# A change to a kernel

A Trainium2 kernel in raw Bass. Each change is traced through the code before it is run; then its result is given, and at the end why.

## The inputs

From the reference program:

~~~python
D_MODEL = 1024
BATCH = 1
SEQ = 256
DEPTH = 2
GRID_W = 64
N_Q_HEADS = 8
N_KV_HEADS = 2
HEAD_DIM = 64
Q_BLOCK = 128
ROPE_THETA = 10000.0
ATTN_WIDTH = N_Q_HEADS * HEAD_DIM
KV_WIDTH = N_KV_HEADS * HEAD_DIM
SGU_GROUPS = 8
SGU_WIDTH = 512
SGU_GROUP_DIM = SGU_WIDTH // SGU_GROUPS
SGU_CHUNK = 128
Q_END = ATTN_WIDTH
K_END = Q_END + KV_WIDTH
V_END = K_END + KV_WIDTH
Z_END = V_END + 2 * SGU_WIDTH
GA_END = Z_END + D_MODEL
IN_COLS = GA_END + D_MODEL
N_EXPERTS = 64
TOP_K = 8
N_GROUPS = 8
TOPK_GROUPS = 4
EXPERT_FF = 256
SHARED_FF = 256
ROUTED_SCALE = 2.5
MOE_BLOCK = 128
ALPHA = (2 * DEPTH) ** 0.25
BETA = (8 * DEPTH) ** -0.25
CTX_LEN = 256
N_MIXERS = 2
N_ATT = (DEPTH + 1) // 2
N_RWKV = DEPTH // 2
ATT_Q_HEADS = D_MODEL // HEAD_DIM
ATT_KV_HEADS = ATT_Q_HEADS // 4
ATT_GROUP = ATT_Q_HEADS // ATT_KV_HEADS
WINDOW = 128
BLOCK = 128
ROPE_BASE = 10000.0
RWKV_HEADS = D_MODEL // HEAD_DIM
DECAY_LORA = 64
ICLR_LORA = 64
GATE_LORA = 128
D_FF = 4 * D_MODEL
def setup_inputs(seed=0):
    out = dict(first_inputs(seed))
    for name, value in second_inputs(seed + 1).items():
        if name != "x":
            out[name + "_2"] = value
    return out
def setup_inputs(seed=0):
    import zlib
    import numpy as np
    out = dict(_drawn_inputs(seed))
    spreads = {}
    factors = {'q_scale': 8.0,
     'k_scale': 8.0,
     'sgu_ln_g': 8.0,
     'sgu_ln_b': 8.0,
     'b_spatial': 8.0,
     'w_branch_a': 2.785,
     'att_q_gain_2': 8.0,
     'att_k_gain_2': 8.0,
     'att_sink_2': 8.0,
     'rwkv_w1_2': 5.009,
     'rwkv_w2_2': 4.826,
     'rwkv_gn_g_2': 2.769,
     'rwkv_gn_b_2': 28.036}
    for name, (base, spread) in spreads.items():
        noise = np.random.default_rng([zlib.crc32(name.encode()), seed]).standard_normal(out[name].shape)
        drawn = base * np.exp(spread * noise) if base else spread * noise
        out[name] = jnp.asarray(drawn.astype(out[name].dtype))
    for name, factor in factors.items():
        out[name] = (out[name] * factor).astype(out[name].dtype)
    return out
~~~

## The kernel

This version passes the check below. Parts that the changes do not touch are left out, as marked.

~~~python
import math
from itertools import chain, groupby
from contextlib import ExitStack
import numpy as np
import concourse.bass as bass
from concourse import mybir
from concourse.alu_op_type import AluOpType as ALU
ACT = mybir.ActivationFunctionType
F32 = mybir.dt.float32
F32R = mybir.dt.float32r
AX = mybir.AxisListType.X
ALPHA = 4.0 ** 0.25
# ... lines 13 to 57 left out
        self.tiles, self.of = tiles, {}
# ... lines 59 to 70 left out
        self.places, self.tiles, self.landed, self.of, self.at = places, tiles, landed, {}, {}
# ... lines 72 to 95 left out
    def cp(self, out, in_, key=None):
        self.act(out, in_, ACT.Copy, key)
# ... lines 98 to 102 left out
    def tt(self, out, a, b, op, key=None):
        self.e.wait_ge(*self.done.now())
        self.e.tensor_tensor(out, a, b, op).then_inc(*self.done(key))
# ... lines 106 to 120 left out
    def cp(self, out, a, key=None):
        self.e.wait_ge(*self.done.now())
        self.e.tensor_copy(out, a).then_inc(*self.done(key))
# ... lines 124 to 142 left out
    dims = [list(d) for d in a.ap]
# ... lines 144 to 148 left out
    ins = None
    for i, (a, b) in enumerate(pairs):
        ins = pe.matmul(out, a, b, start=start and i == 0, stop=stop and i == len(pairs) - 1)
    return ins
def program(nc, D, out):
    ctx = ExitStack()
    with ctx:
# ... lines 156 to 166 left out
        ident = sb("ident", 128)
# ... lines 168 to 182 left out
        psum = Banks([ctx.enter_context(nc.psum_tensor(f"ps{i}", [128, 512], F32)) for i in range(8)])
# ... lines 184 to 219 left out
        def load(sp, key, used, src, parts=None, also=()):
# ... lines 221 to 227 left out
            sp.dma_start(dst, src).then_inc(*weights.landed[i](key, 16))
# ... lines 229 to 248 left out
        def partial_dve(dve, do, n):
# ... lines 250 to 253 left out
            for k in (2 * q, 2 * q + 1):
                src = w[:, k % 2 * 1024:k % 2 * 1024 + 1024]
# ... lines 256 to 303 left out
        def later_dve(dve, do, i):
            for m in range(len(LATER_AT)):
                if LATER_AT[m] == i:
# ... lines 307 to 311 left out
                    for k in (2 * q, 2 * q + 1):
                        src = piece[:, k % 2 * 1024:k % 2 * 1024 + 1024]
# ... lines 314 to 319 left out
        def later_mods_pe(pe, i):
            for w in range(len(LATER)):
# ... lines 322 to 331 left out
                if TURNS_AT[w] == i:
# ... lines 333 to 335 left out
                    for c in range(2):
                        ins = pe.transpose(b[:, c * 128:c * 128 + 128], stage[:, w % 2 * 256 + c * 128:w % 2 * 256 + c * 128 + 128],
                                           ident[:, :])
# ... lines 339 to 354 left out
        class Pump:
# ... lines 356 to 364 left out
            def until(self, blk, l, *vs):
                todo = [n for n, p in enumerate(PIECES) if p[:2] == (blk, l) and p[2] in vs]
# ... lines 367 to 374 left out
        def pe_pump(pe):
# ... lines 376 to 385 left out
            def closes(n, blk, l, v, q):
# ... lines 387 to 390 left out
                reach(pe, *at["ident"])
                for c in range(2):
                    ins = pe.transpose(b[:, c * 128:c * 128 + 128], st[:, c * 128:c * 128 + 128], ident[:, :])
# ... lines 394 to 416 left out
        def turned_pe(pe, l, which, ready):
# ... lines 418 to 425 left out
            for t in range(2):
# ... lines 427 to 429 left out
                for k2 in range(4):
                    for kk in range(2):
                        c = kk * 256 + t * 128
                        ins = pe.transpose(psum.of["turned", l, which, k2][:, c:c + 128], xk[:, t, 2 * k2 + kk, :], ident[:, :])
# ... lines 434 to 455 left out
        def ln_rest(dve, do, key, t, g, bvec, dst, i):
            f = slice(i * 1024, i * 1024 + 1024)
# ... lines 458 to 465 left out
        def rope_dve(dve, do, key, src, tmp, nt, nh, gain, cs, sn, swap):
            ss = small[:, 64:64 + nt * nh].rearrange("p (t h) -> p t h", t=nt)
            do.tt(tmp, src, src, ALU.mult)
# ... lines 469 to 471 left out
            do.tt(src, src, bc(ss, 3, 64), ALU.mult)
            do.tt(src, src, bc(gain, 1, nt), ALU.mult)
            for t in range(2):
                s_, t_ = src[:, t], tmp[:, t]
# ... lines 476 to 510 left out
        def attend_pe(pe, pump, H, between=None):
            name = H.name
            for i in range(H.n + 2):
                psum.among = H.others(i)
                if i < H.n:
# ... lines 516 to 531 left out
                    if masked:
                        for h in (2 * i, 2 * i + 1):
                            for t in range(2):
                                o = 128 - 128 * t
                                pe.matmul(H.scores_of(h, t)[:, o:o + 128], ident[:, :], H.mask[:, t, o:o + 128], start=False,
# ... lines 537 to 540 left out
                for g in range(max(H.span(i - 1), H.span(i - 2))):
                    if g < H.span(i - 1):
                        for h in (2 * i - 2, 2 * i - 1):
# ... lines 544 to 546 left out
                            for c in range(2):
                                for t in range(2):
                                    o, kc = c * 256 + t * 128, (2 * g + c) * 128
                                    ins = pe.transpose(b[:, o:o + 128], H.weights_of(h, t)[:, kc:kc + 128], ident[:, :])
                            ins.then_inc(*made((name, "turned", h, g)))
                    if g < H.span(i - 2):
# ... lines 553 to 564 left out
                        ins.then_inc(*made((name, "values", i - 2, g)))
                if i > 1 and i % 2 == 0:
# ... lines 567 to 570 left out
                    for p in range(2):
                        for t in range(2):
                            for x in range(2):
# ... lines 574 to 576 left out
                                ins = pe.matmul(b[64 * x:64 * x + 64, p * 256 + t * 128:p * 256 + t * 128 + 128], by, ident[:, :],
# ... lines 578 to 584 left out
        def attend_dve(dve, pump, H, between=None):
            do, name = VectorSteps(dve, formed), H.name
            def turned_copy(h, g):
                if h // 2 > 1:
                    dve.wait_ge(*at[name, "values", h // 2 - 2, H.span(h // 2 - 2) - 1])
                dve.wait_ge(*at[name, "turned", h, g])
                do.cp(H.PT[h // 2 % 2][g][h % 2], psum.of[name, "turned", h, g][:, 0:512], (name, "turned out", h, g))
            for i in range(H.n + 2):
                for x in range(2):
                    h = 2 * i + x
                    two = slice(2 * h, 2 * h + 2)
# ... lines 596 to 614 left out
                if H.sinks is not None and i % 2 and i < H.n:
                    j = i // 2
                    f = slice(8 * j, 8 * j + 8)
                    do.tt(H.rest[:, f].rearrange("p (a t) -> p a t", t=2), H.low[:, f].rearrange("p (a t) -> p a t", t=2),
                          bc(H.sinks[:, 4 * j % 16:4 * j % 16 + 4], 2, 2), ALU.subtract, (name, "rest", j))
                if i > 1 and i % 2 == 0:
                    j = i // 2 - 1
                    f = slice(8 * j, 8 * j + 8)
# ... lines 623 to 627 left out
                if i > 2 and i % 2:
                    j = (i - 3) // 2
                    dve.wait_ge(*at[name, "shares out", j])
                    dve.wait_ge(*at[name, "values", i - 2, H.span(i - 2) - 1])
# ... lines 632 to 637 left out
        def attend_act(act, H):
            do, name = ScalarSteps(act, acted), H.name
            for i in range(H.n + 2):
                for x in range(2):
                    h = 2 * i + x
                    for t in range(2):
# ... lines 644 to 651 left out
                        if t == 0 and x < H.span(i - 1):
                            hh = 2 * i - 1
                            if i > 2:
                                act.wait_ge(*at[name, "values", i - 3, H.span(i - 3) - 1])
# ... lines 656 to 658 left out
                if H.sinks is not None and i % 2 and i < H.n:
                    j = i // 2
                    f = slice(8 * j, 8 * j + 8)
# ... lines 662 to 669 left out
        def ended(eng, name, *others):
            for other in others:
                eng.wait_ge(*at["end", name, other])
# ... lines 673 to 695 left out
        M = MixerMemory()
# ... lines 697 to 702 left out
        def mixer_pool(pool, l):
# ... lines 704 to 708 left out
            for dst, src in ((M.gain, D["qk_gain"][l].partition_broadcast(128)), (M.tabs, D["rope1"]),
# ... lines 710 to 713 left out
                pool.dma_start(dst, src).then_inc(*tables["mixer"](("mixer", l), 16) if dst is M.ws else tables["mixer"](None, 16))
# ... lines 715 to 740 left out
        def mixer_pe(pe, pump, l):
            reach(pe, *at["ident"])
# ... lines 743 to 783 left out
            for a in range(3):
                b, old = psum.take(("qkT", l, a), ("qkT out", l, a))
                freed(pe, old)
                for s in range(2):
                    for t in range(2):
                        if a < 2:
                            src = M.q4[:, t, 4 * a + 2 * s:4 * a + 2 * s + 2, :].rearrange("p h d -> p (h d)")
                        else:
                            src = M.TM[:, t * 256 + s * 128:t * 256 + s * 128 + 128]
                        ins = pe.transpose(b[:, s * 256 + t * 128:s * 256 + t * 128 + 128], src, ident[:, :])
# ... lines 794 to 808 left out
            for a in range(2):
                b, old = psum.take(("obT", l, a), ("obT out", l, a))
                freed(pe, old)
                for s in range(2):
                    for t in range(2):
                        ins = pe.transpose(b[:, s * 256 + t * 128:s * 256 + t * 128 + 128],
                                           M.Zv[:, t, (2 * a + s) * 128:(2 * a + s) * 128 + 128], ident[:, :])
# ... lines 816 to 1034 left out
        def moe_pe(pe, l):
# ... lines 1036 to 1072 left out
            for i, (v, n) in enumerate(((E.mk, 64), (E.Gt, 65))):
                for t in range(2):
                    o = i * 256 + t * 128
                    ins = pe.transpose(b[0:64, o:o + 128], v[:, t * n:t * n + 64], ident[:, :])
# ... lines 1077 to 1086 left out
            def gather(Q, k, i):
# ... lines 1088 to 1090 left out
                for kk in range(2):
                    ins = group(pe, b[:, kk * 256:kk * 256 + 256],
                                [(x_.rearrange("p (t k d) -> p t k d", t=2, k=8)[:, t, k + kk, :],
# ... lines 1094 to 1118 left out
            for p, new, Q, ks in rounds(l):
# ... lines 1120 to 1125 left out
                if p >= 0:
                    reach(pe, *at["hp", l, p])
                    for j in range(2):
                        ins = pe.transpose(b[:, j * 128:j * 128 + 128], E.HP[:, j * 128:j * 128 + 128], ident[:, :])
# ... lines 1130 to 1132 left out
                if new is not None:
                    reach(pe, *at["chosen", l, new // 2])
                    for t in range(2):
                        c = t * 256 + new % 2 * 128
                        ins = pe.transpose(b[:, 256 + t * 128:384 + t * 128], E.SelW[new // 2 % 2][:, c:c + 128], ident[:, :])
# ... lines 1138 to 1175 left out
                def block():
                    for e in range(64):
# ... lines 1178 to 1185 left out
                        with pe.If(full):
# ... lines 1187 to 1190 left out
                            for t in range(2):
                                pe.wait_ge(*at["over h", l, e, t])
                                for j in range(2):
                                    ins = pe.transpose(b[:, j * 256 + t * 128:j * 256 + t * 128 + 128],
                                                       E.HA[:, 512 + t * 256 + j * 128:640 + t * 256 + j * 128], ident[:, :])
# ... lines 1196 to 1207 left out
                if new == SHARE:
# ... lines 1209 to 1213 left out
                    for t in range(2):
                        reach(pe, *at["shared h", l, t])
                        for j in range(2):
                            ins = pe.transpose(b[:, j * 256 + t * 128:j * 256 + t * 128 + 128],
                                               E.HA[:, 512 + t * 256 + j * 128:640 + t * 256 + j * 128], ident[:, :])
# ... lines 1219 to 1243 left out
        def moe_act(act, l):
# ... lines 1245 to 1267 left out
            for p, new, Q, ks in rounds(l):
                if p >= 0:
                    for nh in range(2):
                        act.wait_ge(*at["yf", l, p, nh])
                        y = slice(nh * 512, nh * 512 + 512)
# ... lines 1273 to 1276 left out
                def block():
                    more = ScalarSteps(act, over_act)
                    for e in range(64):
                        if e:
                            act.wait_ge(*at["over", "pe", l, e - 1])
                        for i, name in enumerate(("w_gate", "w_up", "w_down")):
# ... lines 1283 to 1305 left out
        def moe_dve(dve, l):
# ... lines 1307 to 1323 left out
            turns = bass.AP(wrap.tensor, wrap.offset, [list(wrap.ap[0]), [16, 16], [1, 4], [1, 8]])
            do.tt(sums, bc(sg, 2, 4), turns, ALU.add)
# ... lines 1326 to 1339 left out
            for t in range(2):
                e64 = slice(t * 64, t * 64 + 64)
# ... lines 1342 to 1352 left out
            def choose(Q, seat=E.sv, weight=E.gtv, shift=0):
                for e, n, w, o_ in alike(Q):
                    do.tt(selected(E.SelA, Q, w, o_, n), bc(bc(E.iota[:, 0:w], 1, n), 1, 2), bc(seat[:, :, e:e + n], 3, w),
# ... lines 1356 to 1367 left out
            do.ts(E.scaled, ident[:, :], ALPHA, None, ALU.mult, None)
# ... lines 1369 to 1398 left out
            for p, new, Q, ks in rounds(l):
# ... lines 1400 to 1407 left out
                if p >= 0:
# ... lines 1409 to 1414 left out
                    for nh in range(2):
                        y = slice(nh * 512, nh * 512 + 512)
# ... lines 1417 to 1453 left out
            for t in range(2):
                for nh in range(2):
                    f = slice(nh * 512, nh * 512 + 512)
# ... lines 1457 to 1460 left out
                f = slice(t * 1024, t * 1024 + 1024)
# ... lines 1462 to 1511 left out
        def eighths_pe(pe, key, streams, m):
            banks = []
            for s in streams:
                b, old = psum.take((key, "squares", s), (key, "root", s))
                freed(pe, old)
                banks.append(b)
            for k in range(8):
                for s, b in zip(streams, banks):
# ... lines 1520 to 1523 left out
        def eighths_dve(dve, do, key, l, which, streams, m):
            for s in streams:
                norm_factor(dve, do, key, l, which, s, m.Rs[s], m.AB)
            for q in range(4):
                f = slice(2 * q, 2 * q + 2)
# ... lines 1529 to 1542 left out
        def v8(a):
            return a.rearrange("p (k t) -> p k t", k=8)
# ... lines 1545 to 1547 left out
        class MlpMemory:
            def __init__(self, nseg):
# ... lines 1550 to 1567 left out
                self.sq = [v8(v) for v in self.sq]
# ... lines 1569 to 1588 left out
            def half(self, kk, h):
                return self.h1[h][:, kk, :] if self.n == 256 else self.h1[0][:, kk, h * 128:h * 128 + 128]
# ... lines 1591 to 1596 left out
        def mlp_sp(sp, pump, l):
# ... lines 1598 to 1603 left out
            for m, (s, j) in enumerate(PAIRS[l]):
# ... lines 1605 to 1631 left out
        def out_pe(pe, l, n, seats):
# ... lines 1633 to 1636 left out
            t0, t1 = slice(0, 128), slice(128, 256)
# ... lines 1638 to 1642 left out
            for p, seat in zip(PRODUCTS, seats):
                if j == 0:
                    _, old = psum.hold(seat, ("p", l, "out", s, p), (FREES[p], l, "out", s))
# ... lines 1646 to 1656 left out
        def back_pe(pe, s, q):
# ... lines 1658 to 1661 left out
            for kk in range(2):
                k = 2 * q + kk
                for t, c in enumerate(((c11, c21), (c12, c22))[k // 4]):
                    ins = pe.transpose(b[:, kk * 256 + t * 128:kk * 256 + t * 128 + 128], c[:, k % 4 * 128:k % 4 * 128 + 128],
                                       ident[:, :])
            ins.then_inc(*made(("back", s, q)))
        def rows_pe(pe, n):
# ... lines 1669 to 1671 left out
            for i in range(4):
                o = slice(i * 128, i * 128 + 128)
# ... lines 1674 to 1676 left out
                else:
                    t, h = divmod(n - 2, 2)
                    ins = pe.transpose(b[:, o], X[0][:, 4 * h + i, t * 128:t * 128 + 128], ident[:, :])
            ins.then_inc(*made(("rows", n)))
        def mlp_pe(pe, pump, l, nseg):
# ... lines 1682 to 1691 left out
            for n, (s, j) in enumerate(PAIRS[l]):
# ... lines 1693 to 1703 left out
        def mlp_act(act, l, nseg, before):
            do, m = ScalarSteps(act, acted), MLP[l]
            eighths_act(act, do, ("mlp", l), l, 1, range(nseg), m, (before + " added",))
            def squares(i):
                act.wait_ge(*at["c21", l, i])
                for k, h in enumerate(m.h1):
# ... lines 1710 to 1784 left out
        def tokens_dve(dve, do, l, nseg):
# ... lines 1786 to 1788 left out
            parts = [(r, *(t[q] for t in m.tokens)) for q, r in enumerate(m.raw)]
# ... lines 1790 to 1799 left out
        def back_dve(dve, do, s, q):
            dve.wait_ge(*at["back", s, q])
            for kk in range(2):
                k = 2 * q + kk
                x = X[s][:, k, :]
                do.stt(x, psum.of["back", s, q][:, kk * 256:kk * 256 + 256], mv2[:, 0, 5, k, s:s + 1], x, ALU.mult, ALU.add,
                       ("mlp added", 0, s, k))
        def mlp_dve(dve, pump, l, nseg, before):
# ... lines 1808 to 1813 left out
            for i in range(16):
# ... lines 1815 to 1822 left out
                elif i < 8:
                    do.ts(m.diag[:, i * 128:i * 128 + 128], ident[:, :], mv2[:, 1, 5, i, 0:1], None, ALU.mult, None,
                          "diag" if i == 7 else None)
            ahead = context_dve(dve, do) if l == 0 else iter(())
            for n, (s, j) in enumerate(pairs):
# ... lines 1828 to 1854 left out
        def rows_pool(pool):
            do, m, (c11, _, _, c22) = VectorSteps(pool, filled), MLP[1], results(1)
            pool.wait_ge(*at["rows out", 5])
            for t, c in enumerate((c11, c22)):
# ... lines 1859 to 1868 left out
        class AttentionMemory:
            def first(self, h):
                return 1 - h // 16
            def __init__(self):
# ... lines 1873 to 1876 left out
                self.sq = [v8(self.PP[:, s * 2048:s * 2048 + 2048]) for s in range(2)]
                self.Rs = self.R, self.R
                self.xT = self.qT[:, 0:2048]
                self.hv = v8(self.hT)
# ... lines 1881 to 1885 left out
                self.qv = v8(self.qT)
                self.kv = self.kT.rearrange("p (a t) -> p a t", a=4)
                self.ov = v8(self.oT)
# ... lines 1889 to 1891 left out
        B = AttentionMemory()
# ... lines 1893 to 1923 left out
        def turning_pe(pe, s, src, warm=0):
            sv = src.rearrange("p (t n) -> p t n", t=2)
            for k2 in range(4):
# ... lines 1927 to 1931 left out
                for kk in range(2):
                    for t in range(2):
                        k = 2 * k2 + kk
                        ins = pe.transpose(b[:, kk * 256 + t * 128:kk * 256 + t * 128 + 128], sv[:, t, k * 128:k * 128 + 128],
                                           ident[:, :])
                ins.then_inc(*made(("columns", s, k2)))
        def attention_pe(pe, pump):
# ... lines 1939 to 1963 left out
            for a in TURNS:
# ... lines 1965 to 1967 left out
                for t in range(4):
                    if a < 8:
                        src = B.q4[:, t, 2 * a:2 * a + 2, :].rearrange("p h d -> p (h d)")
                    else:
                        src = B.TM[:, t * 512 + (a - 8) * 128:t * 512 + (a - 8) * 128 + 128]
                    ins = pe.transpose(b[:, t * 128:t * 128 + 128], src, ident[:, :])
# ... lines 1974 to 2085 left out
                dve.wait_ge(*at["attended", mt, 0])
                add_gated(do, 0, 0, mt, psum.of["attended", mt, 0], 1, ("attention added", mt))
            end("attention", "dve", formed)
        class ScanMemory:
            def __init__(self):
# ... lines 2091 to 2097 stand in the diff
                    self.base, *[2048] * 7, *[256] * 4, 512, 256)
                mixv, self.AB = carve(self.base + 18480 - 2048, 2048, 16)
                self.xx, self.aT, self.xg = v8(xx), v8(aT), v8(xg)
                self.mixed = v8(mixa), v8(mixb), v8(mixc), v8(mixv)
                self.sq = self.r, self.mixed[0]
# ... lines 2103 to 2106 left out
                self.kd = v8(kd)
                self.SG = s0, s1
                self.rec, self.mix0 = v8(tiles[3]), v8(tiles[4])
                self.G = [self.r, v8(tiles[4])]
                self.tq, self.var = zip(*[carve(self.base + d * 9240, 2048, 512) for d in range(2)])
                self.tq = [v8(a) for a in self.tq]
# ... lines 2113 to 2118 stand in the diff
                (AR, BK, C, Ep, pc, GB, GK, GL0, GL1, Xn, Xt, Y, BN, KN, VN) = carve(
                    R.base + d * 9240, 1024, 1024, 512, 520, 16, 1024, 1024, *[512] * 8)
                self.AR, self.BK, self.GB, self.GK = (
                    a.rearrange("p (a e t) -> p a e t", a=8, e=2) for a in (AR, BK, GB, GK))
                self.GL = [v8(GL0), v8(GL1)]
                self.Xn, self.Xt, self.Y, self.C = (v8(a) for a in (Xn, Xt, Y, C))
                self.BKN, self.VU = [v8(BN), v8(KN)], [v8(VN), self.C]
                self.T, self.U1 = self.GL[0], self.Xn
                self.Ep = v8(Ep)
# ... lines 2128 to 2144 left out
        def between(beside, second, n):
            for i, _ in enumerate(beside):
# ... lines 2147 to 2153 left out
        def features_sp(sp, s):
            def wide(m, *qs):
                for q in qs:
                    load(sp, ("w_rkv", s, m, q), ("wide", s, m, q), D["w_rkv"][m, q])
            weights.size = 3
            wide(1, 0, 1, 2, 3)
# ... lines 2160 to 2167 left out
            wide(2, 0, 1, 2, 3)
# ... lines 2169 to 2171 left out
        def wide_pe(pe, s, m, src):
            for q in range(4):
                w = weights.of["w_rkv", s, m, q].rearrange("p (k c) -> p k c", k=8)
                b, old = psum.take(("wide", s, m, q), ("wide out", s, m, q))
                freed(pe, old)
                reach(pe, *at["w_rkv", s, m, q])
                for c in range(2):
                    for k in range(8):
                        if c == 0 and q == 0:
                            reach(pe, *at["mix", s, m, k])
                        ins = pe.matmul(b[:, c * 256:c * 256 + 256], w[:, k, c * 128:c * 128 + 128], src[:, k, :],
                                        start=k == 0, stop=k == 7)
                    if c:
                        ins.then_inc(*made(("wide", s, m, q)))
                    yield
        def features_pe(pe, s):
            def lora(name, src, m, n, low, nd):
# ... lines 2189 to 2193 left out
                group(pe, b[0:n, 0:256], [(w[:, k, :], src[:, k, :]) for k in range(8)]).then_inc(*made(("low " + name, s)))
# ... lines 2195 to 2212 left out
            for n, _ in enumerate(wide_pe(pe, s, 1, R.mixed[0])):
# ... lines 2214 to 2219 left out
            reach(pe, *at["kk squared", s])
            b, old = psum.take(("kk sums", s), ("kk root", s))
# ... lines 2222 to 2224 left out
            ins.then_inc(*made(("kk sums", s)))
            for d in lora("w", R.mixed[2], 3, 128, R.low[0], 2):
                if d == 0:
                    spread_pe(pe, ("kk", s), R.rows, ("kk inverse", s), 0 if s else 7)
# ... lines 2229 to 2249 left out
        def head_sum(pe, b, k, src):
            j = 32 * (k % 4)
            return pe.matmul(b[j:j + 32, k // 4 * 256:k // 4 * 256 + 256], tri[:, 0:32], src[:, k, :], start=True, stop=True)
# ... lines 2253 to 2264 left out
        def spread_dve(dve, do, key, dst, done=None):
# ... lines 2266 to 2269 left out
        def sums_pe(pe, key, src, ready):
            reach(pe, *at["scan"])
            reach(pe, *at[ready])
            for q in range(4):
                b, old = psum.take((key, q), (key, "out", q))
                freed(pe, old)
                for c in range(2):
                    ins = pe.matmul(b[:, c * 256:c * 256 + 256], R.bo, src[:, 2 * q + c, :], start=True, stop=True)
                ins.then_inc(*made((key, q)))
        def features_act(act, s, before):
# ... lines 2280 to 2283 left out
            def wide(m, dst, qs):
                for q in qs:
                    act.wait_ge(*at["wide", s, m, q])
                    do.cp(dst[:, 2 * q:2 * q + 2, :], halves_of(("wide", s, m, q)), ("wide out", s, m, q))
            def lora(name, n, func, low, bias_of, outs):
                act.wait_ge(*at["low " + name, s])
                do.act(low[0:n, :], psum.of["low " + name, s][0:n, 0:256], func, ("low " + name + " out", s))
                for d, dst in enumerate(outs):
# ... lines 2292 to 2297 left out
            wide(1, R.k, range(4))
            lora("a", 64, ACT.Copy, R.low[1], lambda d: vec("a0"), [R.aT])
            act.wait_ge(*at["kk sums", s])
            do.act(R.rows, psum.of["kk sums", s][:, :], ACT.Sqrt, ("kk root", s))
# ... lines 2302 to 2308 left out
                        act.wait_ge(*at["gate up", d, q])
                        do.cp(R.G[d][:, 2 * q:2 * q + 2, :], halves_of(("gate up", d, q)), ("gate up out", d, q))
            end(("features", s), "act", acted)
        def values_act(act, s):
            do = ScalarSteps(act, acted)
# ... lines 2314 to 2320 stand in the diff
            do, sg = VectorSteps(dve, formed), R.sg[d].rearrange("p k t -> p (k t)")
            dve.wait_ge(*at["up w out", s, d, 7])
            for q in range(4):
                f = slice(q * 512, q * 512 + 512)
                do.scan(sg[:, f], scanm, sg[:, f])
                yield
        def mix(do, s, m, dst, ks=range(8)):
# ... lines 2328 to 2334 left out
        def context_dve(dve, do):
# ... lines 2336 to 2358 left out
            for i, (m, dst) in enumerate(zip((2, 4, 1, 3), R.mixed)):
# ... lines 2360 to 2362 left out
        def features_dve(dve, s, before):
# ... lines 2364 to 2368 left out
            dve.wait_ge(*at["wide out", s, 1, 3])
            for k in range(8):
                do.ts(R.kk[:, k, :], R.k[:, k, :], vec("k_k")[:, k:k + 1], None, ALU.mult, None)
            do.tt(R.xx, R.kk, R.kk, ALU.mult, ("kk squared", s))
# ... lines 2373 to 2376 left out
            dve.wait_ge(*at["kk root", s])
            do.ts(R.rows, R.rows, 1e-12, None, ALU.max, None)
            do.rcp(R.rows, R.rows, ("kk inverse", s))
            for _ in decays_dve(dve, s, 0):
                pass
            spread_dve(dve, do, ("kk", s), R.kk)
            for h in range(2):
                f = slice(4 * h, 4 * h + 4)
                dve.wait_ge(*at["up a out", s, 0, 4 * h + 3])
                do.tt(R.b[:, f, :], R.kk[:, f, :], R.aT[:, f, :], ALU.mult)
# ... lines 2387 to 2406 left out
        def steps(s, d):
            order = list(chunks(d))
            for j, c in enumerate(order):
# ... lines 2410 to 2412 left out
                    z = ("z", "start", d) if s == 1 else ("z", 1, d, order[-1])
                yield j, c, z, order[j + 1] if j < 3 else None
        def each_head():
            for a in range(8):
                for o in (0, 64):
# ... lines 2418 to 2423 stand in the diff
            m, ne = SB[d], 2 if s == 0 else 1
            Z = R.Z[d]
            def bank(key, *freed_by):
                b, old = psum.take(key, *freed_by)
                freed(pe, old)
                return v8(b[:, :])
            def heads(b, lhs, rhs, start=True, stop=True, cross=False):
                for a, o in each_head():
                    yield pe.matmul(b[other(o) if cross else o, a, :], lhs[o, a, :], rhs[o, a, :], start=start and a == 0,
                                    stop=stop and a == 7)
            def turned(b, src):
                for a, o in each_head():
                    yield pe.matmul(b[o, a, :], src[o, a, :], ident[o, o], start=True, stop=True)
            def moved(b, src):
                for o in (slice(0, 64), slice(64, 128)):
# ... lines 2439 to 2452 stand in the diff
            def by_values(t):
                for i, k in each_head():
                    yield pe.matmul(t[i // 4][k, i % 4, :], m.GK[k, i, 0, :], m.VU[k.start // 64][k, i, :], start=i % 4 == 0,
                                    stop=False)
            def by_state(t):
                for a, o in each_head():
                    k, i = seat(a, o)
                    yield pe.matmul(t[i // 4][k, i % 4, :], m.AR[o, a, 0, :], Z[o, a, :], start=False, stop=i % 4 == 3)
            def read(y, G, away):
                for a, o in each_head():
                    k, i = seat(a, o)
                    r = other(k) if away else k
                    yield pe.matmul(y[a // 4][o, a % 4, :], m.VU[a // 4][r, i, :], G[r, i, 1, :],
                                    start=not away and a % 4 == 0, stop=away and a % 4 == 3)
# ... lines 2467 to 2469 left out
            def two_banks(name):
                banks = []
                for h in range(2):
                    b, old = psum.take(("%s" % name, s, d, c, h), (name + " out", s, d, c, h))
                    freed(pe, old)
                    banks.append(b[:, 0:256].rearrange("p (a t) -> p a t", a=4))
                return banks
            def to_state(dz):
                for a, o in each_head():
                    _, i = seat(a, o)
# ... lines 2480 to 2484 left out
            for j, c, z, _ in steps(s, d):
# ... lines 2486 to 2490 left out
                banks = []
                for h in range(2):
# ... lines 2493 to 2500 left out
                        freed(pe, old)
                        halves_ = [b[:, x:x + 256].rearrange("p (a e t) -> p a e t", a=4, e=1) for x in (0, 256)]
                    banks.append(halves_)
                pairs(banks)
                yield
# ... lines 2506 to 2513 stand in the diff
                xt = bank(key("xt", 0), key("xt out", 0))
                reach(pe, *at[key("first")])
                xn, = alternate(turned(xn, m.GL[0]))
                xn.then_inc(*made(key("xn", 0)))
                moved(xt, m.GL[0]).then_inc(*made(key("xt", 0)))
                yield
                for lev in range(1, 5):
# ... lines 2521 to 2525 left out
                    if (s, d, j) == (0, 0, 3):
                        bb, old = psum.take(("bonus", lev - 1), ("bonus", "out", lev - 1))
                        freed(pe, old)
                        reach(pe, *at["bonus part", lev])
                        for e in range(2):
                            ins = pe.matmul(bb[:, e * 256:e * 256 + 256], R.bo, R.bonus[:, 2 * lev - 2 + e, :], start=True,
                                            stop=True)
                        ins.then_inc(*made(("bonus", lev - 1)))
                    if lev == 4:
# ... lines 2535 to 2542 stand in the diff
                    reach(pe, *at[key("xt out", lev - 1)])
                    if lev < 4:
                        bn = bank(key("xn", lev), key("xn out", lev))
                        bt = bank(key("xt", lev), key("xt out", lev))
# ... lines 2547 to 2549 left out
                    else:
# ... lines 2551 to 2554 left out
                        reach(pe, *at[key("vn out")])
                        reach(pe, *at[key("gk out", 1)])
                        values, = alternate(by_values(t))
                        values.then_inc(*made(key("t values")))
                    yield
                reach(pe, *at[z])
                reach(pe, *at[key("t values")])
# ... lines 2562 to 2576 left out
                if s == 0:
                    y = two_banks("y")
                    last, = alternate(read(y, m.GK, False))
                    last.then_inc(*made(key("y values")))
# ... lines 2581 to 2584 left out
                if s == 0:
                    reach(pe, *at[key("y values")])
# ... lines 2587 to 2600 left out
        def scan_act(act, s, d):
            do, m = ScalarSteps(act, acted), SB[d]
            def bank(key):
                return v8(psum.of[key][:, :])
# ... lines 2605 to 2609 left out
            def decays(j, c):
# ... lines 2611 to 2616 left out
                if d == 0:
                    if j:
                        act.wait_ge(*at["ar", s, d, chunks(d)[j - 1]])
                    do.act(m.C, sums, ACT.Exp, ("inverse", s, d, c), scale=EXPM05)
                    do.act(m.Ep[:, :, 1:65], sums, ACT.Exp, ("decays", s, d, c), scale=-EXPM05)
                else:
                    do.act(m.C, m.Ep[:, :, 0:64], ACT.Exp, ("inverse", s, d, c), scale=EXPM05)
                    do.act(m.Ep, m.Ep, ACT.Exp, ("decays", s, d, c), scale=-EXPM05)
            for j, c, _, after in steps(s, d):
# ... lines 2626 to 2636 left out
                for lev in range(1, 5):
                    if (s, d, j) == (0, 0, 2):
                        act.wait_ge(*at["rk", lev])
                        for k in (2 * lev - 2, 2 * lev - 1):
                            do.act(R.bonus[:, k, :], R.bonus[:, k, :], ACT.Copy, ("bonus part", lev) if k % 2 else None,
                                   scale=vec("r_k")[:, k:k + 1])
                    if lev == 4:
                        act.wait_ge(*at[key("vn")])
                        if after is not None:
                            act.wait_ge(*at["k", s, d, after])
                        for h, o in enumerate((slice(0, 64), slice(64, 128))):
                            do.cp(m.VU[h][o], bank(key("vn"))[o], key("vn out") if h else None)
# ... lines 2649 to 2665 left out
                if s == 0:
# ... lines 2667 to 2669 left out
                    if (d, j) == (0, 3):
                        act.wait_ge(*at["bonus", "out", 3])
                        for k in range(8):
                            do.act(R.bonus[:, k, :], R.bonus[:, k, :], ACT.Identity, "bonus done" if k == 7 else None,
                                   bias=vec("gn_b")[:, k:k + 1])
                yield
        def scan_dve(dve, s, d):
            do, m, ne = VectorSteps(dve, formed), SB[d], 2 if s == 0 else 1
            def bank(key):
                return v8(psum.of[key][:, :])
# ... lines 2680 to 2683 left out
            def scaled(j, c):
                t = slice(c * 64, c * 64 + 64)
# ... lines 2686 to 2688 left out
                do.stt(m.AR[:, :, 0, :], R.kk[:, :, t], -1.0, m.after, ALU.mult, ALU.mult, ("ar", s, d, c) if s else None)
# ... lines 2690 to 2694 left out
            for j, c, z, after in steps(s, d):
# ... lines 2696 to 2724 left out
                for lev in range(1, 5):
                    dve.wait_ge(*at[key("ax", lev)])
                    do.tt(m.Y, bank(key("ax", lev)), bc(m.I, 1, 8), ALU.add, key("ax out", lev))
                    if lev == 1 and d == 1 and after is not None:
                        from_the_end(after)
                    yield
                    if (s, d, j) == (0, 0, 3):
# ... lines 2732 to 2739 stand in the diff
                dve.wait_ge(*at[key("w")])
                dve.wait_ge(*at[key("t out", 1)])
                do.tt(m.T, m.T, bank(key("w")), ALU.add, key("w out"))
                yield
                dve.wait_ge(*at[key("u")])
# ... lines 2745 to 2752 left out
                yield
        def scan_pool(pool, s, d):
            do, m = VectorSteps(pool, filled), SB[d]
            def grown(j, c):
                t = slice(c * 64, c * 64 + 64)
# ... lines 2758 to 2765 stand in the diff
                if j == 0:
                    grown(0, c)
                    if d:
                        yield
# ... lines 2770 to 2774 left out
                for lev in range(1, 5):
# ... lines 2776 to 2780 left out
                    if (s, d, j) == (0, 0, 1):
                        pool.wait_ge(*at["gate low", 1])
                        do.tt(R.bonus[:, 2 * lev - 2:2 * lev, :], R.rec[:, 2 * lev - 2:2 * lev, :], R.k[:, 2 * lev - 2:2 * lev, :],
# ... lines 2784 to 2815 left out
        def ahead_act(act):
            do, ab = ScalarSteps(act, acted), R.AB[:, 0:8]
            act.wait_ge(*at["mlp added", 0, 0, 7])
            for q in range(4):
                f = slice(2 * q, 2 * q + 2)
# ... lines 2821 to 2836 left out
        def ahead_dve(dve):
# ... lines 2838 to 2842 left out
            for t in (slice(0, 128), slice(128, 256)):
                do.rcp(R.Rs[0][:, t], R.Rs[0][:, t])
                yield
            for q in range(4):
                f = slice(2 * q, 2 * q + 2)
# ... lines 2848 to 2852 left out
            for q in range(4):
                f = slice(2 * q, 2 * q + 2)
# ... lines 2855 to 2860 left out
            for q in range(4):
                f = slice(2 * q, 2 * q + 2)
# ... lines 2863 to 2890 left out
        def read_dve(dve, d):
# ... lines 2892 to 2901 left out
            dve.wait_ge(*at["bonus done"])
            for k in range(8):
                do.stt(Yd[:, k, :], Yd[:, k, :], vec("gn_g")[:, k:k + 1], R.bonus[:, k, :], ALU.mult, ALU.add)
# ... lines 2905 to 2946 left out
        def rwkv_dve(dve):
# ... lines 2948 to 2955 left out
            for q in range(4):
                f = slice(2 * q, 2 * q + 2)
# ... lines 2958 to 3017 left out
        def pool(gp):
            gp.memset(ident[:, :], 0.0).then_inc(*filled("zeros"))
            gp.wait_ge(*at["zeros"])
            gp.affine_select(out=ident[:, :], in_=ident[:, :], compare_op=ALU.not_equal, fill=1.0, base=0,
                             pattern=[[-1, 128]], channel_multiplier=1).then_inc(*filled("ident"))
# ... lines 3023 to 3057 left out
    K, N = w.shape[0] // 128, w.shape[1]
# ... lines 3059 to 3065 left out
def layout(I):
# ... lines 3067 to 3140 left out
    C = np.repeat(c, 2, 1)
    Sg = np.stack([-s, s], -1).reshape(256, 64)
    A["rope1"] = np.ascontiguousarray(np.stack([C, Sg]).reshape(2, 2, 128, 64).transpose(2, 0, 1, 3)).reshape(128, 256)
    A.update(layout2(I))
    return A, off
def layout2(I):
# ... lines 3147 to 3170 left out
    C = np.concatenate([np.cos(ar), np.cos(ar), np.cos(ac), np.cos(ac)], 1)
    Sg = np.concatenate([-np.sin(ar), np.sin(ar), -np.sin(ac), np.sin(ac)], 1)
    A["rope2"] = np.ascontiguousarray(
        np.stack([C, Sg]).astype(np.float32).reshape(2, 2, 128, 64).transpose(2, 0, 1, 3)).reshape(128, 256)
# ... lines 3175 to 3177 left out
    one = p[:, None] // 64 == np.arange(32)[None, :] % 2
# ... lines 3179 to 3207 left out
~~~

## The check

Each version is built for the chip and then run in the instruction-level simulator with its race detector on. The run must end, and the outputs must be finite and agree with the reference within bounds. A version can fail by a data race, a semaphore race, a deadlock, NaN or inf, wrong values, a read of memory that it has not written, or a refusal by the build. The simulator fills memory that was never written with NaN and refuses most reads of bytes that still belong to an earlier tile. The race detector takes semaphore waits and drains, with what follows from them, as order. Queue order serves between TensorE's matmuls and transposes, except in the row-tile case below; on another engine it does not order a compute instruction's write after an earlier compute instruction's read, whatever the distance. It also counts as data races, when nothing orders them, two engines on one PSUM bank and 32-partition quadrant, reads included; two matmuls from different row tiles of one tiling mode into one bank and quadrant; and two Pool instructions in which different Q7 cores both read or both write the same 16 partitions, the cores being counted from each operand's start partition. A wait on an engine's compute instruction covers its earlier compute instructions. Most reads of SBUF or PSUM bytes last written under another tensor's name are refused, padding included.

## Change 1, to the kernel above

~~~diff
--- before.py
+++ after.py
@@ -2091,7 +2091,8 @@
                 r, k_, kk, b_, sg0, sg1, vT, z0, z1, self.cs, self.bo, self.kvec = carve(
                     0, *[2048] * 7, 512, 512, 1088, 128, 8)
                 self.base = 7 * 2048 + 1024 + 1088 + 128 + 8
-                self.r, self.k, self.kk, self.b, self.vT = (v8(a) for a in (r, k_, kk, b_, vT))
+                self.r, self.k, self.kk, self.b = (v8(a) for a in (r, k_, kk, b_))
+                self.vraw, self.vT = vT, vT.rearrange("p (i c g t) -> p g i c t", i=4, c=4, g=2)
                 self.sg = v8(sg0), v8(sg1)
                 self.Z = [z.rearrange("p (a v) -> p a v", a=8) for z in (z0, z1)]
                 xg, xx, aT, mixa, mixb, mixc, kd, lo0, lo1, s0, s1, self.rows, self.R1 = carve(
@@ -2113,6 +2114,10 @@
                 self.bonus = X[1]
             def dst_of(self, s, k):
                 return self.h[:, k, :]
+            def values(self, q):
+                return self.vT[:, q // 2, q % 2 * 2:q % 2 * 2 + 2, :, :]
+            def both_values(self, i, c):
+                return self.vraw[:, i * 512 + c * 128:i * 512 + c * 128 + 128]
         R = ScanMemory()
         class ScanBuffers:
             def __init__(self, d):
@@ -2314,7 +2319,7 @@
             for q in range(4):
                 yield
                 act.wait_ge(*at["wide", s, 2, q])
-                do.cp(R.vT[:, 2 * q:2 * q + 2, :], psum.of["wide", s, 2, q][:, :].rearrange("p (c t) -> p c t", c=2),
+                do.cp(R.values(q), psum.of["wide", s, 2, q][:, :].rearrange("p (i c t) -> p i c t", i=2, c=4),
                       ("wide out", s, 2, q))
                 yield
         def decays_dve(dve, s, d):
@@ -2418,6 +2423,8 @@
                     yield a, slice(o, o + 64)
         def seat(a, o):
             return slice(a // 4 * 64, a // 4 * 64 + 64), o.start // 16 + a % 4
+        def at_half(a, e):
+            return e if a > 3 else 1 - e
         def other(o):
             return slice(64, 128) if o.start == 0 else slice(0, 64)
         def scan_pe(pe, s, d):
@@ -2439,14 +2446,13 @@
                     ins = pe.matmul(b[other(o), :, :].rearrange("p a t -> p (a t)"), ident[o, o],
                                     src[o, :, :].rearrange("p a t -> p (a t)"), start=True, stop=True)
                 return ins
-            def turned_pair(b, a, src, away):
-                k, i = seat(a, slice(0, 64))
-                return pe.matmul(b[other(k) if away else k, i::4, :], src, ident[:, :], start=True, stop=True)
+            def turned_square(b, i, src):
+                return pe.transpose(b[:, i::4, :], src, ident[:, :])
             def pairs(banks):
                 for a, o in each_head():
                     k, i = seat(a, o)
                     for e in range(2):
-                        ins = pe.matmul(banks[o.start // 64][e][k if e else other(k), i % 4, :, :], m.BK[o, a, e, :],
+                        ins = pe.matmul(banks[o.start // 64][e][k if e else other(k), i % 4, :, :], m.BK[o, a, at_half(a, e), :],
                                         m.AR[o, a, 0:ne, :], start=True, stop=True)
                     if a == 7:
                         ins.then_inc(*made(("pairs", s, d, c, o.start // 64)))
@@ -2506,8 +2512,7 @@
                 turns = [bank(key("bkn", h), key("bkn out", h)) for h in range(2)]
                 for h in range(2):
                     for a in range(4 * h, 4 * h + 4):
-                        turned_pair(turns[h], a, m.BK[:, a, 0, :], True)
-                        ins = turned_pair(turns[h], a, m.BK[:, a, 1, :], False)
+                        ins = turned_square(turns[h], a % 4, m.BK[:, a, :, :])
                     ins.then_inc(*made(key("bkn", h)))
                 yield
                 xn = bank(key("xn", 0), key("xn out", 0))
@@ -2535,8 +2540,8 @@
                         vn = bank(key("vn"), key("vn out"))
                         if d == j == 0:
                             reach(pe, *at["wide out", s, 2, 3])
-                        for a in range(8):
-                            ins = turned_pair(vn, a, R.vT[:, a, c * 64:c * 64 + 64], False)
+                        for i in range(4):
+                            ins = turned_square(vn, i, R.both_values(i, c))
                         ins.then_inc(*made(key("vn")))
                     yield
                     reach(pe, *at[key("ax out", lev)])
@@ -2732,8 +2737,9 @@
                         q = lev - 1
                         dve.wait_ge(*at["wide out", 0, 2, 3])
                         dve.wait_ge(*at["bonus", q])
-                        do.tt(R.bonus[:, 2 * q:2 * q + 2, :], R.vT[:, 2 * q:2 * q + 2, :],
-                              psum.of["bonus", q][:, :].rearrange("p (c t) -> p c t", c=2), ALU.mult, ("bonus", "out", q))
+                        do.tt(R.bonus[:, 2 * q:2 * q + 2, :].rearrange("p i (c t) -> p i c t", c=4), R.values(q),
+                              psum.of["bonus", q][:, :].rearrange("p (i c t) -> p i c t", i=2, c=4), ALU.mult,
+                              ("bonus", "out", q))
                     yield
                 yield
                 yield
@@ -2758,8 +2764,10 @@
                 if j:
                     pool.wait_ge(*at["bkn", s, d, chunks(d)[j - 1], 1])
                 pool.wait_ge(*at["inverse", s, d, c])
-                do.tt(m.BK[:, :, 0, :], R.b[:, :, t], m.C, ALU.mult, ("b", s, d, c))
-                do.tt(m.BK[:, :, 1, :], R.k[:, :, t], m.C, ALU.mult, ("k", s, d, c))
+                for e, (src, name) in enumerate(((R.b, "b"), (R.k, "k"))):
+                    for f in (slice(0, 4), slice(4, 8)):
+                        do.tt(m.BK[:, f, at_half(f.start, e), :], src[:, f, t], m.C[:, f, :], ALU.mult,
+                              (name, s, d, c) if f.start else None)
             for j, c, z, after in steps(s, d):
                 def key(*what):
                     return what[0], s, d, c, *what[1:]
~~~

### Trace

1. The diff, in order.
 - ScanMemory: `self.vT` becomes a five-axis view "p g i c t" of the same 2048 columns, and `self.vraw` is the flat slice.
 - Helpers: `values(q)` and `both_values(i, c)`.
 - `values_act`: the ACT copy writes `R.values(q)` from a bank seen as [128, 2, 4, 64].
 - `at_half(a, e)`: gives the position of b or k inside `m.BK`.
 - `scan_pe`: `turned_pair` (plain matmul, 64 output partitions) becomes `turned_square` (PE transpose, 128). `pairs` reads BK through `at_half`.
 - Bank "bkn": one transpose per a instead of two matmuls.
 - Bank "vn": four transposes instead of eight matmuls.
 - `scan_dve`: the bonus product uses four-axis views.
 - `scan_pool`: two products into BK become four.

2. Does the new vT view hold the same logical data? The flat column is i*512 + c*128 + g*64 + t. `values(q)` takes g = q // 2 and i from q % 2 * 2. For q=0, blocks k=0,1 get g=0, i=0,1. For q=1, k=2,3 get g=0, i=2,3. For q=3, k=6,7 get g=1, i=2,3. So k = 4g + i. The last element is 1536+384+64+63 = 2047, which is in bounds, and no two blocks overlap. The source bank column is i*256 + c*64 + t, matching the earlier (block, 256 tokens) split with chunk c at 64c. The copy has three free axes on both sides.

3. Does the bonus product pair the same elements? `R.bonus[:, 2*q:2*q+2, :]` split as "p i (c t)" has shape [128, 2, 4, 64], as do `R.values(q)` and the PSUM view of `("bonus", q)`. Only one tensor input is in PSUM. Three free axes in a DVE `tt` already occur in `choose`, with nested `bc`. The waits on "wide out" and "bonus" stand unchanged, so the bytes are written first.

4. Which values reach bank "vn"? Earlier, block a went to partitions `a // 4 * 64` onward, at column blocks i::4 with i = a % 4. The new source `both_values(i, c)` has 128 columns: the first 64 are block i, the rest block i+4. The transpose puts source column j on output partition j, so block i lands on 0..63 and block i+4 on 64..127. Source partitions 0..63 fall in column block i and 64..127 in i+4. For i=0: blocks 0 and 4, column blocks 0 and 4. For i=3: blocks 3 and 7, column blocks 3 and 7. All eight column blocks on both halves are filled, exactly as before, and `m.VU[h][o]` reads them after "vn".

5. Is BK's swap consistent between Pool, `pairs` and the transpose? For a=0, `at_half(0, 0)` is 1 and `at_half(0, 1)` is 0, so k sits first and b second. The transpose sends k to partitions 0..63 and b to 64..127. The old code sent b to `other(k)` = 64..127 and k to 0..63: equal. For a=3, the same. For a=4 and 7, b sits first and goes to 0..63, k to 64..127; the old half was 64, with b at `other` = 0..63: equal. Column blocks a % 4 and a % 4 + 4 match `i::4` from the old seat. `pairs` keeps its output addresses and fetches b for e=0 and k for e=1 through the same function.

6. Pool writes: for f=slice(0,4) the index is 1-e, for f=slice(4,8) it is e. Shapes are [128, 4, 64] for output, `src[:, f, t]` and `m.C[:, f, :]`. Over four products every (a, position) is written once. The event is named only when `f.start` is 4. Could a consumer run early? The unnamed first product still goes through `done(None)`, and each `tt` first waits on `done.now()`, so the named "b" or "k" follows both halves. The count grows, but the event's value is taken from the same step counter.

7. Does the last read of C still precede its overwriting? C doubles as `VU[1]`. ACT waits on `at["k", s, d, after]` before writing VU, and that name now marks the fourth product, the last read of C. For reuse of BK, Pool still waits on "bkn" of the preceding chunk, h=1, whose increment is on the final transpose. The Trainium skill's TensorE page says matmuls start and complete in program order, so `pairs` and the h=0 transposes are covered.

8. Does the transpose read BK too early? It reads both positions, where each old matmul read one. `pairs` stands before it on the same engine and reads both positions of every block, so its requirement is at least as strong. The exact reach lines (2486 to 2500) are left out, but "k" finishes after "b", so waiting on it covers all four products.

9. PSUM legality. Output `b[:, i::4, :]` is [128, 2, 64]: 128 fp32 columns in one 2 KiB bank, with a gap. The Trainium skill's PSUM page limits the stepped-output displacement to 1- and 2-byte elements; these banks are fp32. Clearing of written bits by successive transposes does no harm, since no sum accumulates in "bkn" or "vn" and data is kept. All these use the full row tile, so no pair from different row tiles arises.

10. Operand form. The source `m.BK[:, a, :, :]` keeps two free axes (2 by 64, contiguous), while the printed transposes use flat sources and outputs. Does the builder object? The old matmul accepted output `i::4` against a flat 128-column identity, so matching by count is accepted there. The builder's transpose shape test is not printed, which leaves a small build risk. The source types already matched `ident` in the old matmuls, so the pairing of types is unchanged.

11. Names: `at_half` stands in program scope before both users. The loop variable i in the "vn" branch replaces no printed value needed later. No printed line calls `turned_pair` afterwards, and every printed use of R.vT has been converted.

12. Forecast: layout, event names and reuse orders all agree. The riskiest new access is the transpose of `m.BK[:, a, :, :]` into `b[:, i::4, :]`. Its data is closed by `m.BK[:, f, at_half(f.start, e), :]` and its hazards by the "bkn" wait. What remains is an unseen shape test in the builder. A pass is expected.

Verdict before the run: it passes the check (chance of passing: 85 in 100).

### Result

The version passed the check. It also gave the right result on a Trainium2 chip.

## Why change 1 passed

A near version was refused by the build:

~~~text
AssertionError: matmul: the stationary operand (lhsT) lowers to [[45384, 128], [1024, 2], [1, 64]], which must be a [K, M] pattern with exactly one free dimension (got 3 dims including the partition dim); slice or rearrange lhsT so its free dims merge (the compiler back end: "RHS AP can only have one free dimension")
  line 2405, in in_turn: if next(w, "over") == "over":
  line 2794, in with_ahead: for _ in scan:
  line 2539, in scan_pe: ins = turned_square(vn, i, R.vT[:, i::4, c * 64:c * 64 + 64])
  line 2445, in turned_square: return pe.transpose(b[:, i::4, :], src, ident[:, :])
~~~

From that version to this one:

~~~diff
--- before.py
+++ after.py
@@ -2092,5 +2092,6 @@
                     0, *[2048] * 7, 512, 512, 1088, 128, 8)
                 self.base = 7 * 2048 + 1024 + 1088 + 128 + 8
-                self.r, self.k, self.kk, self.b, self.vT = (v8(a) for a in (r, k_, kk, b_, vT))
+                self.r, self.k, self.kk, self.b = (v8(a) for a in (r, k_, kk, b_))
+                self.vraw, self.vT = vT, vT.rearrange("p (i c g t) -> p g i c t", i=4, c=4, g=2)
                 self.sg = v8(sg0), v8(sg1)
                 self.Z = [z.rearrange("p (a v) -> p a v", a=8) for z in (z0, z1)]
@@ -2114,4 +2115,8 @@
             def dst_of(self, s, k):
                 return self.h[:, k, :]
+            def values(self, q):
+                return self.vT[:, q // 2, q % 2 * 2:q % 2 * 2 + 2, :, :]
+            def both_values(self, i, c):
+                return self.vraw[:, i * 512 + c * 128:i * 512 + c * 128 + 128]
         R = ScanMemory()
         class ScanBuffers:
@@ -2315,5 +2320,5 @@
                 yield
                 act.wait_ge(*at["wide", s, 2, q])
-                do.cp(R.vT[:, 2 * q:2 * q + 2, :], psum.of["wide", s, 2, q][:, :].rearrange("p (c t) -> p c t", c=2),
+                do.cp(R.values(q), psum.of["wide", s, 2, q][:, :].rearrange("p (i c t) -> p i c t", i=2, c=4),
                       ("wide out", s, 2, q))
                 yield
@@ -2537,5 +2542,5 @@
                             reach(pe, *at["wide out", s, 2, 3])
                         for i in range(4):
-                            ins = turned_square(vn, i, R.vT[:, i::4, c * 64:c * 64 + 64])
+                            ins = turned_square(vn, i, R.both_values(i, c))
                         ins.then_inc(*made(key("vn")))
                     yield
@@ -2733,6 +2738,7 @@
                         dve.wait_ge(*at["wide out", 0, 2, 3])
                         dve.wait_ge(*at["bonus", q])
-                        do.tt(R.bonus[:, 2 * q:2 * q + 2, :], R.vT[:, 2 * q:2 * q + 2, :],
-                              psum.of["bonus", q][:, :].rearrange("p (c t) -> p c t", c=2), ALU.mult, ("bonus", "out", q))
+                        do.tt(R.bonus[:, 2 * q:2 * q + 2, :].rearrange("p i (c t) -> p i c t", c=4), R.values(q),
+                              psum.of["bonus", q][:, :].rearrange("p (i c t) -> p i c t", i=2, c=4), ALU.mult,
+                              ("bonus", "out", q))
                     yield
                 yield
~~~

The easiest place to break is the stationary operand of the "vn" transposes. Each must take block i and block i+4 of one chunk, 128 columns in all.

With values kept as eight blocks of 256 tokens, `R.vT[:, i::4, c * 64:c * 64 + 64]` takes 64 columns and then jumps 4*256 = 1024. The near version's message prints exactly this: `[[45384, 128], [1024, 2], [1, 64]]`. The deciding rule comes from the message: lhsT must have exactly one free dimension after merging.

This version stores the values as `"p (i c g t) -> p g i c t"`, so blocks i and i+4 of chunk c are neighbours, and `both_values` returns the flat run from i*512 + c*128, 128 long. `R.values(q)` makes the ACT copy and the bonus product follow the same order (k = 4g + i), so the transposed columns are the right ones.

The other new source, `m.BK[:, a, :, :]`, has steps 64 and 1 with counts 2 and 64, so it merges into 128 contiguous elements. `at_half` puts b and k in the order that sends each to its old partition half. The stepped output `b[:, i::4, :]` is not the stationary operand and was accepted.

The trace in hindsight. The forecast was right. Steps 2, 4 and 5 decided it: they show that the new value order and the BK swap put every block where the old matmuls put it. Step 10 raised the operand form only as an unseen shape test and applied it to `m.BK[:, a, :, :]`. It did not say that the rule needs mergeable free axes, nor that `both_values` exists to meet it. The pass settles that doubt, and those about the `i::4` output and the left-out reach lines that step 8 mentions. The chip run also gave the right result.

To carry over. When smaller matmuls are joined into one transpose, write out the stationary operand's steps and counts and check that its free axes merge into one. If the storage order is changed to achieve this, follow every writer and reader of that buffer.
